# RMS-norm statistics of the two inner norms computed in a four-quadrant token layout and broadcast back through PSUM, with the modulation row banks reassigned

A Trainium2 kernel in raw Bass, reviewed for correctness before it was run.

## The reference

~~~python
import jax, jax.numpy as jnp
from jax import lax
import numpy as np
D_MODEL = 1024
BATCH = 1
SEQ = 256
DEPTH = 2
DEC_BATCH = 8
DEC_SEQ = 8
PAST_LEN = 2048
PAGE_SIZE = 128
MIX_WIDTH = D_MODEL
SGU_HEADS = 4
SGU_WIDTH = MIX_WIDTH // 2
SGU_HEAD_DIM = SGU_WIDTH // SGU_HEADS
CHUNK = 128
POOL_WINDOWS = (2, 4, 8, 16)
POOL_GROUPS = len(POOL_WINDOWS)
POOL_WIDTH = MIX_WIDTH - SGU_WIDTH
POOL_GROUP_DIM = POOL_WIDTH // POOL_GROUPS
POOL_BUF = max(POOL_WINDOWS) - 1
IN_WIDTH = 2 * SGU_WIDTH + POOL_WIDTH
D_FF = 7 * D_MODEL // 2
N_EXPERTS = 8
TOP_K = 2
N_DENSE = (DEPTH + 1) // 2
N_MOE = DEPTH // 2
EPS = 1e-6
kernel_name = 'hybrid_sgu_pool_adaln_decoder_step'
def rmsnorm(x, g):
    xf = x.astype(jnp.float32)
    xf = xf * lax.rsqrt(jnp.mean(xf * xf, axis=-1, keepdims=True) + EPS)
    return xf.astype(x.dtype) * g
def head_layernorm(v, g, b):
    B, L, _ = v.shape
    vf = v.astype(jnp.float32).reshape(B, L, SGU_HEADS, SGU_HEAD_DIM)
    mu = jnp.mean(vf, axis=-1, keepdims=True)
    var = jnp.mean(jnp.square(vf - mu), axis=-1, keepdims=True)
    vn = ((vf - mu) * lax.rsqrt(var + EPS)).reshape(B, L, SGU_WIDTH)
    return vn.astype(v.dtype) * g + b
def adaln_params(c, w, b):
    mod = jax.nn.silu(c) @ w + b
    return jnp.split(mod[:, None, :], 6, axis=-1)
def modulate(x, g, shift, scale):
    return rmsnorm(x, g) * (1 + scale) + shift
def chunk_sgu(u, v_raw, g, b, sgu_w, sgu_b, chunk):
    B, L, _ = v_raw.shape
    v = head_layernorm(v_raw, g, b)
    vc = v.reshape(B, L // chunk, chunk, SGU_HEADS, SGU_HEAD_DIM)
    mask = jnp.tril(jnp.ones((chunk, chunk), dtype=bool))
    w = jnp.where(mask[None], sgu_w[:, :chunk, :chunk], 0).astype(v.dtype)
    bias = sgu_b[:, :chunk].T[None, None, :, :, None]
    mixed = jnp.einsum('hts,bnshd->bnthd', w, vc) + bias
    y = u * mixed.reshape(B, L, SGU_WIDTH)
    return y, v
def pool_mix(buf, p, pos, pool_w, pool_scale):
    B, L, _ = p.shape
    xpad = jnp.concatenate([buf.astype(p.dtype), p], axis=1)
    cs = jnp.cumsum(xpad.astype(jnp.float32), axis=1)
    cs = jnp.concatenate([jnp.zeros((B, 1, POOL_WIDTH), jnp.float32), cs], axis=1)
    pf = p.astype(jnp.float32)
    outs = []
    for gi, win in enumerate(POOL_WINDOWS):
        lo, hi = gi * POOL_GROUP_DIM, (gi + 1) * POOL_GROUP_DIM
        wsum = cs[:, POOL_BUF + 1:, lo:hi] - cs[:, POOL_BUF + 1 - win:POOL_BUF + 1 - win + L, lo:hi]
        cnt = jnp.minimum(win, pos + 1).astype(jnp.float32)[None, :, None]
        outs.append(wsum / cnt - pf[:, :, lo:hi])
    d = jnp.concatenate(outs, axis=-1).astype(p.dtype).reshape(B, L, POOL_GROUPS, POOL_GROUP_DIM)
    y = jnp.einsum('blgc,gcd->blgd', d, pool_w).reshape(B, L, POOL_WIDTH) * pool_scale
    return y, xpad[:, -POOL_BUF:]
def swiglu(h, w1, w3, w2):
    return (jax.nn.silu(h @ w1) * (h @ w3)) @ w2
def moe_swiglu(h, router_w, w1, w3, w2):
    B, L, D = h.shape
    t = h.reshape(B * L, D)
    logits = (t @ router_w).astype(jnp.float32)
    top_v, top_i = lax.top_k(logits, TOP_K)
    gates = jax.nn.softmax(top_v, axis=-1)
    out = jnp.zeros((B * L, D), jnp.float32)
    for e in range(N_EXPERTS):
        w_e = jnp.sum(jnp.where(top_i == e, gates, 0.0), axis=-1)
        out = out + w_e[:, None] * swiglu(t, w1[e], w3[e], w2[e]).astype(jnp.float32)
    return out.astype(h.dtype).reshape(B, L, D)
def setup_inputs(seed: int = 0) -> dict:
    key = jax.random.key(seed)
    ks = jax.random.split(key, 32)
    f32 = jnp.float32
    nrm = lambda k, shape, s: jax.random.normal(k, shape, f32) * s
    gain = lambda k, shape: 1.0 + nrm(k, shape, 0.02)
    return {
        'x_prompt': nrm(ks[0], (BATCH, SEQ, D_MODEL), 1.0),
        'x_sample': nrm(ks[1], (DEC_BATCH, DEC_SEQ, D_MODEL), 1.0),
        'state_pool': nrm(ks[2], (DEPTH, DEC_BATCH, POOL_BUF, POOL_WIDTH), 1.0),
        'c_prompt': nrm(ks[3], (BATCH, D_MODEL), 1.0),
        'c_sample': nrm(ks[4], (DEC_BATCH, D_MODEL), 1.0),
        'norm1_g': gain(ks[5], (DEPTH, D_MODEL)),
        'norm2_g': gain(ks[6], (DEPTH, D_MODEL)),
        'ada_w': nrm(ks[7], (DEPTH, D_MODEL, 6 * D_MODEL), 0.5 * D_MODEL ** -0.5),
        'ada_b': nrm(ks[8], (DEPTH, 6 * D_MODEL), 0.02),
        'w_in': nrm(ks[9], (DEPTH, D_MODEL, IN_WIDTH), D_MODEL ** -0.5),
        'v_norm_g': gain(ks[10], (DEPTH, SGU_WIDTH)),
        'v_norm_b': nrm(ks[11], (DEPTH, SGU_WIDTH), 0.02),
        'sgu_w': nrm(ks[12], (DEPTH, SGU_HEADS, CHUNK, CHUNK), CHUNK ** -0.5),
        'sgu_b': 1.0 + nrm(ks[13], (DEPTH, SGU_HEADS, CHUNK), 0.1),
        'pool_w': nrm(ks[14], (DEPTH, POOL_GROUPS, POOL_GROUP_DIM, POOL_GROUP_DIM), POOL_GROUP_DIM ** -0.5),
        'pool_scale': 1.0 + nrm(ks[15], (DEPTH, POOL_WIDTH), 0.1),
        'branch_a_g': gain(ks[16], (DEPTH, SGU_WIDTH)),
        'branch_b_g': gain(ks[17], (DEPTH, POOL_WIDTH)),
        'w_out': nrm(ks[18], (DEPTH, MIX_WIDTH, D_MODEL), MIX_WIDTH ** -0.5),
        'ffn_w1': nrm(ks[19], (N_DENSE, D_MODEL, D_FF), D_MODEL ** -0.5),
        'ffn_w3': nrm(ks[20], (N_DENSE, D_MODEL, D_FF), D_MODEL ** -0.5),
        'ffn_w2': nrm(ks[21], (N_DENSE, D_FF, D_MODEL), D_FF ** -0.5),
        'router_w': nrm(ks[22], (N_MOE, D_MODEL, N_EXPERTS), D_MODEL ** -0.5),
        'moe_w1': nrm(ks[23], (N_MOE, N_EXPERTS, D_MODEL, D_FF), D_MODEL ** -0.5),
        'moe_w3': nrm(ks[24], (N_MOE, N_EXPERTS, D_MODEL, D_FF), D_MODEL ** -0.5),
        'moe_w2': nrm(ks[25], (N_MOE, N_EXPERTS, D_FF, D_MODEL), D_FF ** -0.5),
        'final_g': gain(ks[26], (D_MODEL,)),
    }
def reference(x_prompt, x_sample, state_pool, c_prompt, c_sample, norm1_g, norm2_g, ada_w, ada_b,
              w_in, v_norm_g, v_norm_b, sgu_w, sgu_b, pool_w, pool_scale, branch_a_g, branch_b_g,
              w_out, ffn_w1, ffn_w3, ffn_w2, router_w, moe_w1, moe_w3, moe_w2, final_g):
    pos_p = jnp.arange(x_prompt.shape[1], dtype=jnp.int32)
    pos_s = PAST_LEN + jnp.arange(x_sample.shape[1], dtype=jnp.int32)
    buf_p0 = jnp.zeros((x_prompt.shape[0], POOL_BUF, POOL_WIDTH), x_prompt.dtype)
    def run_layer(l, x, c, buf, pos, chunk):
        sh1, sc1, gt1, sh2, sc2, gt2 = adaln_params(c, ada_w[l], ada_b[l])
        h = modulate(x, norm1_g[l], sh1, sc1)
        z = h @ w_in[l]
        u = jax.nn.gelu(z[..., :SGU_WIDTH])
        v_raw = jax.nn.gelu(z[..., SGU_WIDTH:2 * SGU_WIDTH])
        p = z[..., 2 * SGU_WIDTH:]
        ya, v = chunk_sgu(u, v_raw, v_norm_g[l], v_norm_b[l], sgu_w[l], sgu_b[l], chunk)
        yb, new_buf = pool_mix(buf, p, pos, pool_w[l], pool_scale[l])
        mix = jnp.concatenate([rmsnorm(ya, branch_a_g[l]), rmsnorm(yb, branch_b_g[l])], axis=-1) @ w_out[l]
        x = x + gt1 * mix
        h = modulate(x, norm2_g[l], sh2, sc2)
        if l % 2 == 0:
            f = swiglu(h, ffn_w1[l // 2], ffn_w3[l // 2], ffn_w2[l // 2])
        else:
            f = moe_swiglu(h, router_w[l // 2], moe_w1[l // 2], moe_w3[l // 2], moe_w2[l // 2])
        x = x + gt2 * f
        return x, new_buf, v
    xp, xs = x_prompt, x_sample
    bufs_p, bufs_s, vs_p, vs_s = [], [], [], []
    for l in range(DEPTH):
        xp, bp, vp = run_layer(l, xp, c_prompt, buf_p0, pos_p, CHUNK)
        xs, bs, vsm = run_layer(l, xs, c_sample, state_pool[l], pos_s, x_sample.shape[1])
        bufs_p.append(bp)
        bufs_s.append(bs)
        vs_p.append(vp[:, -CHUNK:])
        vs_s.append(vsm)
    y_prompt = rmsnorm(xp, final_g)
    y_sample = rmsnorm(xs, final_g)
    pool_state_prompt = jnp.stack(bufs_p, axis=0)
    pool_state_sample = jnp.stack(bufs_s, axis=0)
    chunk_v_prompt = jnp.stack(vs_p, axis=0)
    chunk_v_sample = jnp.stack(vs_s, axis=0)
    return (y_prompt, y_sample, pool_state_prompt, pool_state_sample, chunk_v_prompt, chunk_v_sample)
_drawn_inputs = setup_inputs
def setup_inputs(seed=0):
    import zlib
    import numpy as np
    out = dict(_drawn_inputs(seed))
    spreads = {}
    factors = {'norm2_g': 3.449,
     'v_norm_g': 2.907,
     'v_norm_b': 2.82,
     'branch_a_g': 6.145,
     'branch_b_g': 6.316,
     'final_g': 2.777}
    for name, (base, spread) in spreads.items():
        noise = np.random.default_rng([zlib.crc32(name.encode()), seed]).standard_normal(out[name].shape)
        drawn = base * np.exp(spread * noise) if base else spread * noise
        out[name] = __import__('jax').numpy.asarray(drawn.astype(out[name].dtype))
    for name, factor in factors.items():
        out[name] = (out[name] * factor).astype(out[name].dtype)
    return out
~~~

## The kernel before

This version passed the check below.

Parts that the change does not touch are left out, as marked.

~~~python
from contextlib import ExitStack
import numpy as np
import concourse.bass as bass
import concourse.mybir as mybir
F32 = mybir.dt.float32
F32R = mybir.dt.float32r
I32 = mybir.dt.int32
U32 = mybir.dt.uint32
ALU = mybir.AluOpType
ACT = mybir.ActivationFunctionType
AX = mybir.AxisListType
P = 128
D = 1024
KD = D // P
DEPTH = 2
NP_TOK = 256
NSEQ = 8
TS = 8
NS_TOK = NSEQ * TS
T = NP_TOK + NS_TOK
VBLK = (0, P, T - P)
BLK = [P, P, NS_TOK]
NBLK = len(BLK)
ROWS = 1 + NSEQ
NMOD = 6 * KD
QROWS = 32
H = 4
HALF = 512
BUF = 15
WIN = (2, 4, 8, 16)
PADP = 16
DFF = 3584
B = 512
KB = B // P
NSTEP = DFF // B
E = 8
EPS = 1e-6
NV = 84
R_N1, R_N2, R_ADAB, R_PS, R_AG, R_BG, R_FG = 0, 8, 16, 64, 68, 72, 76
RAW = 6
SPL = 3
EXTRA_MAX = 4
NI = E + EXTRA_MAX
AHEAD = 2
PAD = 4
N_IN, N_OUT, N_FFN = 6, 4, 6 * NSTEP
GROUP_COLS = 4 * B
GROUPS = [(0, 0, 4), (0, 0, 4), (0, 1, 8), (0, 2, 4), (0, 2, 4), (1, 0, 8), (1, 1, 8), (1, 2, 8)]
GROUP_AT = [sum(n for _, _, n in GROUPS[:g]) for g in range(len(GROUPS) + 1)]
FIRST_A, FIRST_B = 0, 1
SELF_A, SELF_B = [2, 6], [3, 7]
GATE2, NEXT = 4, 5
CHUNK = {SELF_B[0]: 4, GATE2: 5}
IN_ORDER = [[(0, 0), (0, 1), (1, 0), (1, 1), (0, 2), (1, 2)], [(0, 0), (1, 0), (0, 1), (1, 1), (0, 2), (1, 2)]]
FIRST_MIXER = [("ada", 4), ("in", 0, 2), ("ada", 4), ("in", 0, 2), ("ada", 4), ("in", 0, 1), ("ada", 4), ("in", 0, 1),
               ("ada", 4), ("out", 0, N_OUT)]
NEXT_MIXER = [("in", 1, 1), ("ada", 6), ("in", 1, 1), ("ada", 2)] + [("in", 1, 1), ("ada", 2)] * 4 + [("out", 1, N_OUT)]
PARTS = FIRST_MIXER + [("ffn", 0, 2), ("ada", 10), ("ffn", 0, 1), ("ada", 2), ("ffn", 0, N_FFN - 3)] + NEXT_MIXER
OUT_ORDER = [(1, 1), (1, 0), (0, 0), (0, 1)]
POOL_BANK = [1, 2, 3, 2]
LAST_BANK = [(0, 1), (6, 7), (2, 5)]
XS_BANK, XS_BANK0, LOGIT_BANK, RANK_BANK, IDX_BANK = (6, 7), (3, 7), 3, 7, 5
ROW_BANK = [6, 7, 7, 7, 6, 7, 7, 7]
TURN_BANK = [5, 7, 5, 1, 4, 5, 5, 5]
KIND = []
START, START_S = {}, {}
n_plain = n_split = 0
for part in PARTS:
    if part[0] == "ada":
        for _ in range(part[1]):
            KIND.append((True, n_plain))
            n_plain += 1
    else:
        START.setdefault(part[0:2], len(KIND))
        START_S.setdefault(part[0:2], n_split)
        for _ in range(part[2]):
            KIND.append((False, n_split))
            n_split += 1
U_OF_PLAIN = [u for u, (plain, _) in enumerate(KIND) if plain]
U_OF_SPLIT = [u for u, (plain, _) in enumerate(KIND) if not plain]
U_MOE, S_MOE = len(KIND), n_split
S_IN = [START_S["in", l] for l in range(DEPTH)]
S_OUT = [START_S["out", l] for l in range(DEPTH)]
S_FFN = START_S["ffn", 0]
U_FFN = U_OF_SPLIT[S_FFN + 4] - 4
def build_program(nc):
# ... lines 87 to 98 left out
    d = {n: nc.dram_tensor(f"in_{n}", s, F32, kind="ExternalInput").ap() for n, s in shapes.items()}
    d['tok_rows'] = nc.dram_tensor("tok_rows", (T, D), F32, kind="Internal").ap()
    d['slot_rows'] = nc.dram_tensor("slot_rows", (P, NBLK), F32, kind="Internal").ap()
    d['mod_rows'] = nc.dram_tensor("mod_rows", (3, KD * ROWS, P), F32, kind="Internal").ap()
    d['item_rows'] = nc.dram_tensor("item_rows", (NI * P, D), F32, kind="Internal").ap()
    o = [nc.dram_tensor(f"out_{i}", s, F32, kind="ExternalOutput").ap() for i, s in enumerate(out_shapes)]
    with ExitStack() as ctx:
        write_program(nc, ctx, d, o)
def write_program(nc, ctx, d, o):
    def sb(name, shape, dt=F32):
        return ctx.enter_context(nc.sbuf_tensor(name, shape, dt))
    def sem(name):
        return ctx.enter_context(nc.semaphore(name))
# ... lines 112 to 118 left out
    def views(name, dt, *phases):
# ... lines 120 to 122 left out
        for ph in phases:
# ... lines 124 to 127 left out
                if len(sh) == 2:
                    v = v.rearrange("p (a b) -> p a b", b=sh[1])
                elif len(sh) == 3:
                    v = v.rearrange("p (a b c) -> p a b c", b=sh[1], c=sh[2])
                got.append(v)
                at += n
            out.append(got)
        return out
    (h_hi, h_lo, g_hi, g_lo), (xs_hi, xs_lo, gt_hi, gt_lo, gt2_hi, gt2_lo, slot_sel, scale_row, shift_row) = views(
        "split", F32R,
        [(KD, T), (KD, T), (KB, T), (KB, T)],
        [(KD, P), (KD, P), (KB, P), (KB, P), (KB, P), (KB, P), (D,), (D,), (D,)])
    scale_row, shift_row = scale_row.bitcast(F32), shift_row.bitcast(F32)
    slot_row = scale_row[:, 0:NBLK * P]
    ey_hi, ey_lo = (v.rearrange("p k c -> p (k c)") for v in (xs_hi, xs_lo))
    x = sb("x", [P, KD, T])
    hf = sb("hf", [P, KD, T])
    sq = hf
    yb = hf[:, H:KD, :]
    rstd = sb("rstd", [P, T])
    stdt = rstd
    mod = sb("mod", [P, DEPTH, NMOD, ROWS])
    gain = sb("gain", [P, DEPTH, 2, KD, ROWS])
    modrow = sb("modrow", [P, B])
    cT = sb("cT", [P, KD, QROWS])
    ident = sb("ident", [P, P])
    ones = sb("ones", [P, P])
    below = sb("below", [P, P])
    iota = sb("iota", [P, P])
    eps = sb("eps", [P, 1])
    (vng, vnb, pw, gw, gs), (x_tok,) = views(
        "mix", F32, [(HALF,), (HALF,), (H, P), (DEPTH, H, P), (DEPTH, H, NS_TOK)], [(NBLK, D)])
    pp = sb("pp", [P, H, PADP + NP_TOK])
    sp_ = sb("sp_", [P, DEPTH, H, NSEQ, BUF + TS])
    rcnt = sb("rcnt", [P, H, PADP])
    first = sb("first", [P, H, PADP])
    pst = sb("pst", [P, HALF])
    g_bias = sb("g_bias", [P, H, P])
    v_stat = sb("v_stat", [P, NBLK * H, 6])
    v_std = sb("v_std", [P, NBLK * H])
    v_rstd = sb("v_rstd", [P, NBLK * H])
    smp = sb("smp", [P, 2, NS_TOK])
    rw = sb("rw", [P, KD, E])
# ... lines 171 to 237 left out
    NEWROWS = NS_TOK + BUF
    sps = hrow[:, 0:H * NEWROWS].rearrange("p (h t) -> p h t", t=NEWROWS)
    iota_i = rstd[:, 0:P].bitcast(I32)
    ps = ctx.enter_context(nc.psum_tensor("ps", [P, 8, 512], F32))
    raw_in = [sem(f"raw_in{i}") for i in range(RAW)]
# ... lines 243 to 254 left out
    zeroed = sem("zeroed")
    const = sem("const")
    c_zero = sem("c_zero")
    half_in = [sem(f"half_in{i}") for i in range(RAW)]
    pool_step = sem("pool_step")
    dve = sem("dve")
    act_c = sem("act_c")
    prep_tr = sem("prep_tr")
    prep_cp = sem("prep_cp")
    masked = sem("masked")
    row_out = sem("row_out")
    row_tr = sem("row_tr")
    mod_add = sem("mod_add")
    x_cp = sem("x_cp")
    x_new = sem("x_new")
    row_sq = sem("row_sq")
    diag_ready = sem("diag_ready")
    sq_ready = sem("sq_ready")
    sq_paired = sem("sq_paired")
    ssum = sem("ssum")
    std_ready = sem("std_ready")
    scaled = sem("scaled")
    sampled = sem("sampled")
    affine = sem("affine")
    hhi = sem("hhi")
    h_ready = sem("h_ready")
    u_out = sem("u_out")
    v_out = sem("v_out")
    p_out = sem("p_out")
    v_var = sem("v_var")
    v_sd = sem("v_sd")
    v_done = sem("v_done")
    win_s = sem("win_s")
    d_done = sem("d_done")
    gate_mm = sem("gate_mm")
    ya_done = sem("ya_done")
    pool_mm = sem("pool_mm")
    yb_done = sem("yb_done")
    st_tr = sem("st_tr")
    st_cp = sem("st_cp")
    stored = sem("stored")
    v_stored = sem("v_stored")
    f_silu = sem("f_silu")
# ... lines 298 to 367 left out
    N_C, N_VEC, N_X = 2, 8, 3
# ... lines 369 to 504 left out
    def _(gp):
# ... lines 506 to 550 left out
        for l in range(DEPTH):
# ... lines 552 to 569 left out
            for k in range(0, H, 2):
                gp.wait_ge(sq_ready, 12 * l + k // 2 + 1)
                g.tensor_tensor(uT[:, k, :], uT[:, k, :], uT[:, k + 1, :], ALU.add).then_inc(sq_paired, 1)
            gp.wait_ge(v_done, l + 1)
# ... lines 574 to 587 left out
        for k in range(0, KD, 2):
            gp.wait_ge(x_new, 2 * KD // 2 + k // 2 + 1)
            g.tensor_tensor(xs_scaled[:, k:k + 2, :].rearrange("p k (b t) -> p k b t", t=TS),
                            x[:, k:k + 2, NP_TOK:T].rearrange("p k (b t) -> p k b t", t=TS),
# ... lines 592 to 660 left out
    def _(act):
# ... lines 662 to 685 left out
        def ada_rows(g):
            act.wait_ge(plain_used, GROUP_AT[g + 1])
            if g >= 1:
                act.wait_ge(row_tr, g)
            a.activation(modrow[:], ps[:, ROW_BANK[g], :], ACT.Copy).then_inc(row_out, 1)
        def std(n, bank, width):
            act.wait_ge(ssum, n + 1)
            a.activation(stdt[:], ps[:, bank, 0:T], ACT.Sqrt, scale=1.0 / width, bias=eps[:]).then_inc(std_ready, 1)
        def first_std():
            act.wait_ge(x_in, 16 * N_X)
            for b in range(NBLK):
                n = BLK[b]
                if b:
                    act.wait_ge(row_sq, b)
                a.activation(x_sq[0:n, 0:D], xtok[0:n, b, :], ACT.Square,
                             accum_out=v_mv[0:n, b, 0:1]).then_inc(row_sq, 1)
            act.wait_ge(row_sq, NBLK)
            act.wait_ge(zeroed, 1)
            a.activation(v_std[:, 0:2], v_mv[:, 0:2, 0], ACT.Sqrt, scale=1.0 / D, bias=eps[:])
            a.activation(v_std[0:NS_TOK, 2:3], v_mv[0:NS_TOK, 2, 0:1], ACT.Sqrt, scale=1.0 / D,
                         bias=eps[0:NS_TOK]).then_inc(std_ready, 1)
        def norm_std(l, which):
            n = 2 * l + which
            for k in range(0, KD, 2):
                if n == 1 and k == 0:
                    hi_to(S_FFN + 2)
                if n == 2 and k == 0:
                    a.activation(etop[:, 0:1], eps[:], ACT.Sqrt)
                    hi_to(S_IN[1] + 1)
                act.wait_ge(x_new, 4 * (n - 1) + k // 2 + 1)
                a.activation(sq[:, k:k + 2, :], x[:, k:k + 2, :], ACT.Square).then_inc(sq_ready, 1)
            std(4 * l + 3 * which, 0, D)
        def norm_affine(l, which):
            n = 2 * l + which
            for b in range(KD // 2):
                if l and b == 2:
                    hi_to(S_IN[1] + 2)
                act.wait_ge(scaled, 4 * n + b + 1)
                for k in (2 * b, 2 * b + 1):
                    a.activation(hf[:, k, 0:NP_TOK], hf[:, k, 0:NP_TOK], ACT.Identity,
                                 scale=gain[:, l, which, k, 0:1],
                                 bias=mod[:, l, 3 * KD * which + k, 0:1]).then_inc(affine, 1)
                act.wait_ge(sampled, 4 * (n - 1) + b + 1)
                act.wait_ge(affine, 8 * (n - 1) + 2 * b + 2)
                a.activation(h_hi[:, 2 * b:2 * b + 2, 0:T], hf[:, 2 * b:2 * b + 2, :], ACT.Copy).then_inc(hhi, 1)
        def first_hi(b0):
            for b in range(b0, b0 + 2):
                act.wait_ge(scaled, b + 1)
                a.activation(h_hi[:, 2 * b:2 * b + 2, 0:T], hf[:, 2 * b:2 * b + 2, :], ACT.Copy).then_inc(hhi, 1)
        def mix_hi(l, k0, n_mix):
            for k in range(0, H, 2):
                act.wait_ge(mixed, n_mix + k // 2 + 1)
                a.activation(h_hi[:, k0 + k:k0 + k + 2, 0:T], hf[:, k0 + k:k0 + k + 2, :], ACT.Copy).then_inc(mixed_hi, 1)
        def yb_copy(l, gi):
            act.wait_ge(pool_mm, H * l + gi + 1)
            a.activation(yb[:, gi, :], ps[:, POOL_BANK[gi], 0:T], ACT.Copy,
                         scale=vec[:, l, R_PS + gi:R_PS + gi + 1]).then_inc(yb_done, 1)
        def p_copies(l, used):
            act.wait_ge(split_used, used)
# ... lines 745 to 756 left out
        def pool_norm(l):
            act.wait_ge(yb_done, H * (l + 1))
            for k in range(0, H, 2):
                a.activation(uT[:, k:k + 2, :], yb[:, k:k + 2, :], ACT.Square).then_inc(sq_ready, 1)
            act.wait_ge(v_var, l + 1)
            a.activation(v_std[:], v_mv[:, :, 1], ACT.Sqrt, bias=eps[:]).then_inc(v_sd, 1)
            std(4 * l + 1, 4, HALF)
            a.activation(etop[:, 0:1], eps[:], ACT.Gelu_apprx_tanh)
# ... lines 765 to 796 left out
        def mixer(l):
# ... lines 798 to 812 left out
            for k in range(0, H, 2):
                a.activation(sq[:, k:k + 2, :], uT[:, k:k + 2, :], ACT.Square).then_inc(sq_ready, 1)
            std(4 * l + 2, 0, HALF)
            mix_hi(l, 0, 4 * l + 2)
            hi_to(S_OUT[l] + N_OUT)
            if l == 0:
                hi_to(S_FFN + 1)
        def norm(l, which):
            norm_std(l, which)
            norm_affine(l, which)
# ... lines 823 to 878 left out
        act.wait_ge(tok_sq, NBLK)
        a.activation(tok_sb[:], tok_ss[:, 0, :], ACT.Identity, scale=1.0 / D, bias=eps[:]).then_inc(tok_sq, 1)
        for b in range(NBLK):
            tok_square(b, 1)
        for b in range(NBLK):
            n = BLK[b]
            act.wait_ge(tok_sq, NBLK + 2 + b)
            a.activation(tok_sd[0:n, b:b + 1], tok_ss[0:n, 1, b:b + 1], ACT.Sqrt, scale=1.0 / D,
                         bias=tok_sb[0:n, b:b + 1]).then_inc(tok_std, 1)
        act.wait_ge(s_mm, 1)
        a.activation(s_tok[:, 0, :], ps[:, 7, 0:E], ACT.Copy).then_inc(s_cp, 1)
        a.activation(s_tok[0:NS_TOK, 1, :], ps[0:NS_TOK, 7, E:2 * E], ACT.Copy).then_inc(s_cp, 1)
        act.wait_ge(tok_rec, 1)
        for half in range(2):
            cols = slice(half * HALF, (half + 1) * HALF)
            for b in range(NBLK):
                n = BLK[b]
                act.wait_ge(xg_done, half * NBLK + b + 1)
                a.activation(htok[0:n, b, cols], htok[0:n, b, cols], ACT.Copy,
                             scale=tok_rs[0:n, b:b + 1]).then_inc(xg_scaled, 1)
        for b in range(NBLK):
            n = BLK[b]
# ... lines 901 to 905 left out
        a.activation(etop[:], dtop[:], ACT.Exp).then_inc(exp_done, 1)
        a.activation(v_std[:, 0:1], eps[:], ACT.Silu).then_inc(y_cp, 1)
        def xs_split_hi(n, banks=XS_BANK):
            for half in range(2):
# ... lines 910 to 963 left out
        def y_norm(b):
# ... lines 965 to 968 left out
            a.activation(y_sd[0:n, b:b + 1], y_ss[0:n, b:b + 1], ACT.Sqrt, scale=1.0 / D,
                         bias=eps[0:n]).then_inc(y_std, 1)
        for b in range(NBLK):
            y_norm(b)
    @block.vector
    def _(ve):
# ... lines 975 to 1003 left out
        for k in range(KD):
            ve.wait_ge(prep_tr, 2 + k)
            v.tensor_copy(x[:, k, :], ps[:, 2 + k % 2, 0:T]).then_inc(x_cp, 1)
        ve.wait_ge(std_ready, 1)
        v.reciprocal(v_rstd[:, 0:2], v_std[:, 0:2])
        step(v.reciprocal(v_rstd[0:NS_TOK, 2:3], v_std[0:NS_TOK, 2:3]))
# ... lines 1010 to 1024 left out
        def ada_add(g):
            ve.wait_ge(row_tr, g + 1)
            l, part, _ = GROUPS[g]
            chunks = slice(2 * KD * part, 2 * KD * (part + 1))
            biases = vec[:, l, R_ADAB + 2 * KD * part:R_ADAB + 2 * KD * (part + 1)]
            if g in CHUNK:
                rows = ps[:, TURN_BANK[g], :].rearrange("p (m q h r) -> p q h m r", m=4, q=2, h=2)[:, :, :, :, 0:ROWS]
                out = mod[:, l, KD * CHUNK[g]:KD * (CHUNK[g] + 1), :].rearrange("p (h m) r -> p h m r", h=2)
                bias = vec[:, l, R_ADAB + KD * CHUNK[g]:R_ADAB + KD * (CHUNK[g] + 1)].rearrange("p (h m) -> p h m", h=2)
                step(v.tensor_tensor(out, rows[:, 0], bias.unsqueeze(3).to_broadcast([P, 2, 4, ROWS]), ALU.add))
                v.tensor_tensor(out, out, rows[:, 1], ALU.add).then_inc(mod_add, 1)
                return
            if g > FIRST_B:
                rows = ps[:, TURN_BANK[g], :].rearrange("p (m j r) -> p j m r", m=4, j=4)[:, :, :, 0:ROWS]
                v.tensor_tensor(mod[:, l, chunks, :].rearrange("p (j m) r -> p j m r", m=4), rows,
                                biases.rearrange("p (j m) -> p j m", m=4).unsqueeze(3).to_broadcast([P, 4, 4, ROWS]),
                                ALU.add).then_inc(mod_add, 1)
                return
            rows = ps[:, TURN_BANK[g], :].rearrange("p (m q c r) -> p q c m r", m=4, q=2, c=2)
            out = mod[:, l, chunks, :].rearrange("p (c h m) r -> p h c m r", c=2, h=2)[:, g]
            bias = biases.rearrange("p (c h m) -> p h c m", c=2, h=2)[:, g]
            step(v.tensor_tensor(out, rows[:, 0, :, :, 0:ROWS], bias.unsqueeze(3).to_broadcast([P, 2, 4, ROWS]), ALU.add))
            v.tensor_tensor(out, out, rows[:, 1, :, :, 0:ROWS], ALU.add).then_inc(mod_add, 1)
        def first_gain(half):
            ve.wait_ge(mod_add, half + 1)
            k = 4 * half
            step(v.scalar_tensor_tensor(out=gain[:, 0, 0, k:k + 4], in0=mod[:, 0, KD + k:KD + k + 4, :], scalar=1.0,
                                        in1=vec[:, 0, R_N1 + k:R_N1 + k + 4].unsqueeze(2).to_broadcast([P, 4, ROWS]),
                                        op0=ALU.add, op1=ALU.mult))
        def ada_gain(l, which):
            ve.wait_ge(mod_add, (SELF_B[l] if which else NEXT) + 1)
            r = (R_N1, R_N2)[which]
            c = (3 * which + 1) * KD
            step(v.scalar_tensor_tensor(out=gain[:, l, which], in0=mod[:, l, c:c + KD, :], scalar=1.0,
                                        in1=vec[:, l, r:r + KD].unsqueeze(2).to_broadcast([P, KD, ROWS]),
                                        op0=ALU.add, op1=ALU.mult))
        def norm_rstd(l, which):
            ve.wait_ge(std_ready, 4 * l + 3 * which + 1)
            step(v.reciprocal(rstd[:], stdt[:]))
        def norm_scale(n, k):
            v.tensor_tensor(hf[:, k:k + 2, :], x[:, k:k + 2, :],
                            rstd[:].unsqueeze(1).to_broadcast([P, 2, T]), ALU.mult).then_inc(scaled, 1)
            ve.wait_ge(scaled, 4 * n + k // 2 + 1)
        def norm(l, which):
            n = 2 * l + which
            if n:
                norm_rstd(l, which)
            def scale_pair(b):
                k = 2 * b
                if n:
                    norm_scale(n, k)
                smp_v = hf[:, k:k + 2, NP_TOK:T].rearrange("p k (b t) -> p k b t", t=TS)
                gn = gain[:, l, which, k:k + 2, 1:ROWS].unsqueeze(3).to_broadcast([P, 2, NSEQ, TS])
                sh = mod[:, l, 3 * KD * which + k:3 * KD * which + k + 2, 1:ROWS].unsqueeze(3).to_broadcast(
                    [P, 2, NSEQ, TS])
                step(v.tensor_tensor(smp_v, smp_v, gn, ALU.mult))
                if n == 0:
                    for q in (k, k + 1):
                        v.tensor_scalar(hf[:, q, 0:NP_TOK], hf[:, q, 0:NP_TOK], gain[:, 0, 0, q, 0:1],
                                        mod[:, 0, q, 0:1], ALU.mult, ALU.add)
                v.tensor_tensor(smp_v, smp_v, sh, ALU.add).then_inc(sampled if n else scaled, 1)
            def lo_pair(b):
                k = 2 * b
# ... lines 1088 to 1090 left out
                else:
                    ve.wait_ge(scaled, b + 1)
                v.tensor_tensor(h_lo[:, k:k + 2, 0:T], hf[:, k:k + 2, :], h_hi[:, k:k + 2, 0:T].bitcast(F32),
                                ALU.subtract).then_inc(h_ready, 1)
# ... lines 1095 to 1161 left out
        def pooled(l):
# ... lines 1163 to 1181 left out
            ins.then_inc(d_done, 1)
        def branch_scale(l, n_std, src, k0, row):
            ve.wait_ge(std_ready, n_std)
            step(v.reciprocal(rstd[:], stdt[:]))
            for k in range(H):
# ... lines 1187 to 1189 left out
                if k % 2:
                    ins.then_inc(mixed, 1)
        def branch_lo(k0, n_mix):
            for k in range(0, H, 2):
                ve.wait_ge(mixed_hi, n_mix + k // 2 + 1)
                v.tensor_tensor(h_lo[:, k0 + k:k0 + k + 2, 0:T], hf[:, k0 + k:k0 + k + 2, :],
                                h_hi[:, k0 + k:k0 + k + 2, 0:T].bitcast(F32), ALU.subtract).then_inc(h_ready, 1)
        def mixer(l):
            lo_to(S_OUT[l] + 1)
# ... lines 1199 to 1231 left out
        def residual(l, mod_chunk, k, src):
# ... lines 1233 to 1236 left out
            if pairs[0]:
                ve.wait_ge(x_new, pairs[0])
            step(v.tensor_tensor(smp[:].rearrange("p k (b t) -> p k b t", t=TS),
                                 src[:, :, NP_TOK:T].rearrange("p k (b t) -> p k b t", t=TS),
                                 gt[:, :, 1:ROWS].unsqueeze(3).to_broadcast([P, 2, NSEQ, TS]), ALU.mult))
            v.tensor_tensor(x[:, k:k + 2, NP_TOK:T], x[:, k:k + 2, NP_TOK:T], smp[:], ALU.add).then_inc(x_new, 1)
            pairs[0] += 1
        def rows_half(half):
# ... lines 1245 to 1252 left out
        def project_out(l):
            s = S_OUT[l]
            lo_to(s + 4)
            for c in range(2):
# ... lines 1257 to 1262 left out
                for m in (0, 2):
# ... lines 1264 to 1267 left out
                    residual(l, 2 * KD, 4 * c + m, ps[:, 4 * c + m:4 * c + m + 2, :])
        ve.wait_ge(ssum, 1)
        for k in range(0, KD, 2):
            step(v.tensor_tensor(hf[:, k:k + 2, :], x[:, k:k + 2, :],
# ... lines 1272 to 1350 left out
        ve.wait_ge(tok_std, NBLK)
        v.reciprocal(tok_rs[:], tok_sd[:]).then_inc(tok_rec, 1)
        ve.wait_ge(tok_rec, 1)
        ve.wait_ge(log_mm, 1)
# ... lines 1355 to 1547 left out
    def _(pe):
        t_ = nc.tensor
        def mm3(out, a_hi, a_lo, b_hi, b_lo, first_, last_):
            t_.matmul(out, a_hi, b_hi, start=first_, stop=False)
            t_.matmul(out, a_hi, b_lo, start=False, stop=False)
            return t_.matmul(out, a_lo, b_hi, start=False, stop=last_)
        def warm(n):
            for _ in range(n):
                t_.matmul(ps[:, 7, 0:P], ones[:], ones[:], start=True, stop=True)
        pe.wait_ge(const, 1)
        warm(5)
# ... lines 1559 to 1561 left out
        ins.then_inc(prep_tr, 1)
        def ada(g, i0, i1):
            n_units = GROUPS[g][2]
            for i in range(i0, i1):
                if i == 0 and g > FIRST_B:
                    pe.wait_ge(row_out, GATE2 if g == NEXT else g)
                u = U_OF_PLAIN[GROUP_AT[g] + i]
                pe.wait_ge(raw_in[u % RAW], 16 * (u // RAW + 1))
                if g <= FIRST_B:
                    pe.wait_ge(half_in[u % RAW], 16 * (u // RAW + 1))
                for j in range(4):
                    k = 2 * i + j // 2 if n_units == 4 else i
                    ins = t_.matmul(ps[QROWS * j:QROWS * (j + 1), ROW_BANK[g], :], cT[:, k, :], raw[:, u % RAW, j, :],
                                    start=(i == 0), stop=(i == n_units - 1))
                ins.then_inc(plain_used, 1)
        def ada_tr(g):
            pe.wait_ge(row_out, g + 1)
            if g >= 1:
                pe.wait_ge(mod_add, g)
            for m in range(4):
                ins = t_.transpose(ps[:, TURN_BANK[g], m * P:(m + 1) * P], modrow[:, m * P:(m + 1) * P], ident[:])
            ins.then_inc(row_tr, 1)
        def sum_squares(n_sq, k0, k1, bank):
            for k in range(k0, k1):
                if k % 2 == 0:
                    pe.wait_ge(sq_ready, n_sq + (k - k0) // 2 + 1)
                ins = t_.matmul(ps[:, bank, 0:T], ones[:], sq[:, k, :], start=(k == k0), stop=(k == k1 - 1))
            ins.then_inc(ssum, 1)
        warm(10)
        def sum_pairs(n, bank):
            for k in range(0, H, 2):
                pe.wait_ge(sq_paired, n + k // 2 + 1)
                ins = t_.matmul(ps[:, bank, 0:T], ones[:], uT[:, k, :], start=(k == 0), stop=(k == H - 2))
            ins.then_inc(ssum, 1)
        pe.wait_ge(x_in, 16 * N_X)
        for k in range(KD):
            if k >= 2:
                pe.wait_ge(x_cp, k - 1)
            for b in range(NBLK):
                n = BLK[b]
                ins = t_.transpose(ps[:, 2 + k % 2, b * P:b * P + n], xtok[0:n, b, k * P:(k + 1) * P], ident[0:n, 0:n])
            ins.then_inc(prep_tr, 1)
        pe.wait_ge(prep_cp, 1)
        ada(FIRST_A, 0, 2)
        pe.wait_ge(vec_in, 16 * N_VEC)
        for l in range(DEPTH):
            ins = t_.transpose(ps[:, 1, l * NV:(l + 1) * NV], vrow[:, l, :], ident[0:NV, 0:NV])
        ins.then_inc(prep_tr, 1)
        pe.wait_ge(diag_ready, 1)
        for b in range(NBLK):
            n = BLK[b]
            ins = t_.matmul(ps[:, 0, b * P:b * P + n], ones[0:n, :], diag[0:n, b, 0:n], start=True, stop=True)
        ins.then_inc(ssum, 1)
        ada(FIRST_A, 2, 4)
        pe.wait_ge(prep_cp, 2)
        ada_tr(FIRST_A)
# ... lines 1618 to 1667 left out
        def project_in_first():
# ... lines 1669 to 1690 left out
            pe.wait_ge(lo_ready, s + 3)
            p_pass(1, wl, h_hi, False, True).then_inc(split_used, 1)
            w = unit(s + 3)
            buffer_tr(0)
# ... lines 1695 to 1759 left out
        def project_in_next():
# ... lines 1761 to 1764 left out
            for j in range(2, N_IN):
                if j == 3 or j == 5:
                    ada(SELF_B[1], 2 * j - 6, 2 * j - 4)
                if j == 2:
                    pe.wait_ge(mod_add, SELF_A[1] + 1)
                if j == 3:
                    pe.wait_ge(p_out, 4)
# ... lines 1772 to 1801 left out
        def mix_pool(l, gi):
            dj, djs = (wb, wsb) if gi % 2 == 0 else (wa, wsa)
            out = ps[:, POOL_BANK[gi], :]
            t_.matmul(out[:, 0:NP_TOK], pw[:, gi, :], dj[:, gi, PADP:], start=True, stop=True)
            t_.matmul(out[:, NP_TOK:T], pw[:, gi, :], djs[:, gi, :, BUF:], start=True, stop=True).then_inc(pool_mm, 1)
        def mod_rows():
            pe.wait_ge(gain_ready, 1)
# ... lines 1809 to 1825 left out
        def x_transpose(b, k):
            n = BLK[b]
            return t_.transpose(ps[0:n, 4 * (k // KB) + b, (k % KB) * P:(k % KB + 1) * P], x[:, k, b * P:b * P + n],
                                ident[:])
        def sample_logits(k0, k1):
            for k in range(k0, k1):
                if k % 2 == 0:
                    pe.wait_ge(xs_scale, k // 2 + 1)
                t_.matmul(ps[0:NS_TOK, LOGIT_BANK, 2 * E:3 * E], xs_scaled[:, k, :], rw[:, k, :], start=False, stop=False)
        def block_logits(b, k0, k1):
            for k in range(k0, k1):
                ins = t_.matmul(ps[:, LOGIT_BANK, b * E:(b + 1) * E], x[:, k, b * P:(b + 1) * P], rwg[:, k, :],
                                start=(k == 0 and b == 0), stop=(k == KD - 1 and b == 1))
            return ins
        def logits(k0, k1):
            block_logits(0, k0, k1)
            sample_logits(k0, k1)
            return block_logits(1, k0, k1)
        def first_rows(part):
            if part == 0:
                pe.wait_ge(x_new, KD + 2)
            if part < NBLK:
                for k in range(KB):
# ... lines 1849 to 1856 left out
        def project_out(l):
# ... lines 1858 to 1861 left out
            else:
                pe.wait_ge(mod_add, SELF_A[0] + 1)
                pe.wait_ge(row_out, SELF_B[0] + 1)
            for q, (r, c) in enumerate(OUT_ORDER):
                wh, wl = unit(s + q)
                if q == 1:
                    pe.wait_ge(std_ready, 4 * l + 3)
                    pe.wait_ge(mod_add, SELF_B[l] + 1)
                pe.wait_ge(h_ready, 12 * l + (6 if r else 8))
                def product(k, m):
                    kk = r * KB + k
                    mc = slice(m * P, (m + 1) * P)
                    out = ps[:, 4 * c + m, 0:T]
                    t_.matmul(out, wh[:, k, mc], h_hi[:, kk, 0:T], start=(r == 1 and k == 0), stop=False)
                    t_.matmul(out, wh[:, k, mc], h_lo[:, kk, 0:T], start=False, stop=False)
                    return t_.matmul(out, wl[:, k, mc], h_hi[:, kk, 0:T], start=False, stop=(r == 0 and k == KB - 1))
                if q < N_OUT - 1:
                    for k in range(KB):
                        if q == 0 and k == 3:
                            pe.wait_ge(ya_done, l + 1)
                            if l == 0:
                                ada_tr(SELF_B[0])
                            sum_squares(12 * l + 2, 0, H, 0)
                        for m in range(4):
                            ins = product(k, m)
                else:
                    for m in range(4):
                        for k in range(KB):
                            if l and m > 1:
                                first_rows(KB * (m - 2) + k)
                            ins = product(k, m)
                        if m == 1:
                            ins.then_inc(half_out, 1)
                ins.then_inc(split_used, 1)
        project_in_first()
        mixer(0)
        project_out(0)
        pe.wait_ge(x_new, 2)
        sum_squares(4, 0, KD, 0)
        pe.wait_ge(x_new, 4)
        ada(GATE2, 0, 4)
        ada(NEXT, 0, 2)
        def up(wh, wl, r, bank0, fresh=False, turn=None):
            for k in range(KB):
                kk = r * KB + k
                if turn is not None and k == 2:
                    ada(turn, 6, 8)
                if turn is not None and k == 3:
                    ada_tr(turn)
                if fresh:
                    pe.wait_ge(h_ready, 8 + kk // 2 + 1)
                for m in range(4):
                    mc = slice(m * P, (m + 1) * P)
                    out = ps[:, bank0 + m, 0:T]
                    t_.matmul(out, wh[:, k, mc], h_hi[:, kk, 0:T], start=(kk == 0), stop=False)
                    t_.matmul(out, wh[:, k, mc], h_lo[:, kk, 0:T], start=False, stop=False)
                    ins = t_.matmul(out, wl[:, k, mc], h_hi[:, kk, 0:T], start=False, stop=(kk == KD - 1))
            ins.then_inc(split_used, 1)
        def down(wh, wl, bank0, gh=g_hi, gl=g_lo):
            for k in range(KB):
                for m in range(4):
                    mc = slice(m * P, (m + 1) * P)
                    out = ps[:, bank0 + m, 0:T]
                    t_.matmul(out, wh[:, k, mc], gh[:, k, :], start=(k == 0), stop=False)
# ... lines 1926 to 1928 left out
        def ffn_unit(j, per):
            pe.wait_ge(lo_ready, per + (S_FFN + 4 + j + 1))
            sl = (S_FFN + 4 + j) % SPL
            return w_hi[:, sl], w_lo[:, sl]
        for j in range(4):
            if j == 2:
                pe.wait_ge(mod_add, NEXT + 1)
            if j == 1:
                ada_tr(GATE2)
                ada(NEXT, 2, 6)
            if j == 0:
                by_pairs(1, unit(S_FFN), 0)
# ... lines 1941 to 1953 left out
                up(*ffn_unit(j, per), j % 2, 4 * (j // 2))
            ffn_down(s)
            pe.wait_ge(f_silu, s + 1)
            down(*ffn_unit(4, per), 0)
            pe.wait_ge(f_mul, s + 1)
            down(*ffn_unit(5, per), 4)
        pe.wait_ge(f_add, 13)
        pe.wait_ge(f_lo, 7)
        down(*unit(S_FFN + 40), 0, h_hi, h_lo)
        pe.wait_ge(f_add, 14)
        wh, wl = unit(S_FFN + 41)
        for m in range(4):
            mc = slice(m * P, (m + 1) * P)
            out = ps[:, 4 + m, 0:T]
            for k in range(KB):
                t_.matmul(out, wh[:, k, mc], h_hi[:, k, :], start=(k == 0), stop=False)
                t_.matmul(out, wh[:, k, mc], h_lo[:, k, :], start=False, stop=False)
                ins = t_.matmul(out, wl[:, k, mc], h_hi[:, k, :], start=False, stop=(k == KB - 1))
            if m == 1:
                ins.then_inc(half_down, 1)
        ins.then_inc(split_used, 1)
        sum_squares(8, 0, KD, 0)
        ada(SELF_A[1], 0, 6)
        project_in_next()
        mixer(1)
        project_out(1)
        pe.wait_ge(x_new, KD + 3)
        for b in range(2):
            for k in range(KB, KB + 2):
                x_transpose(b, k)
        logits(KB, KB + 2)
        pe.wait_ge(x_new, KD + 4)
        for b in range(NBLK):
            for k in range(KB + 2 if b < 2 else KB, KD):
                ins = x_transpose(b, k)
            ins.then_inc(xtok_tr, 1)
        t_.matmul(ps[:, 7, 0:E], ident[0:ROWS, 0:1].to_broadcast([ROWS, P]), s_rows[0:ROWS], start=True, stop=True)
        t_.matmul(ps[0:NS_TOK, 7, E:2 * E], s_sel[0:ROWS], s_rows[0:ROWS], start=True,
                  stop=True).then_inc(s_mm, 1)
        logits(KB + 2, KD).then_inc(log_mm, 1)
        def keep_busy(bank, n):
            for _ in range(n):
                t_.matmul(ps[:, bank, 0:T], ident[:], x[:, 0, 0:T], start=True, stop=True)
        pe.wait_ge(s_cp, 2)
        keep_busy(RANK_BANK, 3)
        pe.wait_ge(chosen_r, 1)
        last = slice(0, NS_TOK)
        ranks = ps[:, RANK_BANK, 2 * P:2 * P + (NBLK + 1) * E]
        t_.matmul(ranks, ones[:], upto[:].rearrange("p b e -> p (b e)"), start=True, stop=False)
        t_.matmul(ranks[:, 0:2 * E], below[:], chosen[:, 0:2, :].rearrange("p b e -> p (b e)"), start=False, stop=False)
        t_.matmul(ranks[:, 2 * E:3 * E], below[last, :], chosen[last, 2, :], start=False, stop=False)
        t_.matmul(ranks[:, 3 * E:4 * E], ones[last, :], chosen[last, 2, :], start=False, stop=True).then_inc(rank_mm, 1)
        keep_busy(LOGIT_BANK, 1)
        pe.wait_ge(oh0_ready, 1)
# ... lines 2008 to 2115 left out
~~~

## The change

The norm before the FFN and the norm that opens the second layer spend ScalarE and VectorE time on a full-width square root and reciprocal of 128 identical rows. The change splits the 320 tokens into four ranges of 80 and sums each range into its own 32-partition quadrant, so the square root and reciprocal run over 80 columns. Four one-row matmuls then spread the result to all partitions in PSUM, and the scaling reads it there. The matmuls of the modulation groups fill TensorE's waits, and two groups move to bank 4 so they can start one residual pair earlier.

~~~diff
--- before.py
+++ after.py
@@ -23,8 +23,10 @@
 NBLK = len(BLK)
 ROWS = 1 + NSEQ
 NMOD = 6 * KD
 QROWS = 32
+TQ = T // 4
+NORM_BANK = 5
 H = 4
 HALF = 512
 BUF = 15
 WIN = (2, 4, 8, 16)
@@ -59,9 +61,9 @@
 OUT_ORDER = [(1, 1), (1, 0), (0, 0), (0, 1)]
 POOL_BANK = [1, 2, 3, 2]
 LAST_BANK = [(0, 1), (6, 7), (2, 5)]
 XS_BANK, XS_BANK0, LOGIT_BANK, RANK_BANK, IDX_BANK = (6, 7), (3, 7), 3, 7, 5
-ROW_BANK = [6, 7, 7, 7, 6, 7, 7, 7]
+ROW_BANK = [6, 7, 7, 7, 4, 7, 4, 7]
 TURN_BANK = [5, 7, 5, 1, 4, 5, 5, 5]
 KIND = []
 START, START_S = {}, {}
 n_plain = n_split = 0
@@ -145,8 +147,9 @@
     sq = hf
     yb = hf[:, H:KD, :]
     rstd = sb("rstd", [P, T])
     stdt = rstd
+    rstd_q = rstd[:, 0:TQ]
     mod = sb("mod", [P, DEPTH, NMOD, ROWS])
     gain = sb("gain", [P, DEPTH, 2, KD, ROWS])
     modrow = sb("modrow", [P, B])
     cT = sb("cT", [P, KD, QROWS])
@@ -272,8 +275,10 @@
     sq_ready = sem("sq_ready")
     sq_paired = sem("sq_paired")
     ssum = sem("ssum")
     std_ready = sem("std_ready")
+    rstd_ready = sem("rstd_ready")
+    rstd_spread = sem("rstd_spread")
     scaled = sem("scaled")
     sampled = sem("sampled")
     affine = sem("affine")
     hhi = sem("hhi")
@@ -713,9 +718,10 @@
                     a.activation(etop[:, 0:1], eps[:], ACT.Sqrt)
                     hi_to(S_IN[1] + 1)
                 act.wait_ge(x_new, 4 * (n - 1) + k // 2 + 1)
                 a.activation(sq[:, k:k + 2, :], x[:, k:k + 2, :], ACT.Square).then_inc(sq_ready, 1)
-            std(4 * l + 3 * which, 0, D)
+            act.wait_ge(ssum, 4 * l + 3 * which + 1)
+            a.activation(rstd_q, ps[:, NORM_BANK, 0:TQ], ACT.Sqrt, scale=1.0 / D, bias=eps[:]).then_inc(std_ready, 1)
         def norm_affine(l, which):
             n = 2 * l + which
             for b in range(KD // 2):
                 if l and b == 2:
@@ -1059,12 +1065,13 @@
                                         in1=vec[:, l, r:r + KD].unsqueeze(2).to_broadcast([P, KD, ROWS]),
                                         op0=ALU.add, op1=ALU.mult))
         def norm_rstd(l, which):
             ve.wait_ge(std_ready, 4 * l + 3 * which + 1)
-            step(v.reciprocal(rstd[:], stdt[:]))
+            v.reciprocal(rstd_q, rstd_q).then_inc(rstd_ready, 1)
+            ve.wait_ge(rstd_spread, 2 * l + which)
         def norm_scale(n, k):
             v.tensor_tensor(hf[:, k:k + 2, :], x[:, k:k + 2, :],
-                            rstd[:].unsqueeze(1).to_broadcast([P, 2, T]), ALU.mult).then_inc(scaled, 1)
+                            ps[:, NORM_BANK, P:P + T].unsqueeze(1).to_broadcast([P, 2, T]), ALU.mult).then_inc(scaled, 1)
             ve.wait_ge(scaled, 4 * n + k // 2 + 1)
         def norm(l, which):
             n = 2 * l + which
             if n:
@@ -1586,8 +1593,23 @@
                 if k % 2 == 0:
                     pe.wait_ge(sq_ready, n_sq + (k - k0) // 2 + 1)
                 ins = t_.matmul(ps[:, bank, 0:T], ones[:], sq[:, k, :], start=(k == k0), stop=(k == k1 - 1))
             ins.then_inc(ssum, 1)
+        def sum_ranges(n_sq, k0, k1):
+            for k in range(k0, k1):
+                if k % 2 == 0:
+                    pe.wait_ge(sq_ready, n_sq + k // 2 + 1)
+                for j in range(4):
+                    ins = t_.matmul(ps[QROWS * j:QROWS * (j + 1), NORM_BANK, 0:TQ], ones[:, 0:QROWS],
+                                    sq[:, k, j * TQ:(j + 1) * TQ], start=(k == 0), stop=(k == KD - 1))
+            return ins
+        def spread_ranges(n):
+            pe.wait_ge(rstd_ready, n)
+            for j in range(4):
+                row = slice(QROWS * j, QROWS * j + 1)
+                ins = t_.matmul(ps[:, NORM_BANK, P + j * TQ:P + (j + 1) * TQ], ones[row, :], rstd_q[row, :],
+                                start=True, stop=True)
+            ins.then_inc(rstd_spread, 1)
         warm(10)
         def sum_pairs(n, bank):
             for k in range(0, H, 2):
                 pe.wait_ge(sq_paired, n + k // 2 + 1)
@@ -1895,12 +1917,15 @@
                 ins.then_inc(split_used, 1)
         project_in_first()
         mixer(0)
         project_out(0)
-        pe.wait_ge(x_new, 2)
-        sum_squares(4, 0, KD, 0)
-        pe.wait_ge(x_new, 4)
-        ada(GATE2, 0, 4)
+        pe.wait_ge(x_new, 3)
+        sum_ranges(4, 0, KD - 2)
+        ada(GATE2, 0, 1)
+        sum_ranges(4, KD - 2, KD).then_inc(ssum, 1)
+        ada(GATE2, 1, 2)
+        spread_ranges(1)
+        ada(GATE2, 2, 4)
         ada(NEXT, 0, 2)
         def up(wh, wl, r, bank0, fresh=False, turn=None):
             for k in range(KB):
                 kk = r * KB + k
@@ -1971,10 +1996,15 @@
                 ins = t_.matmul(out, wl[:, k, mc], h_hi[:, k, :], start=False, stop=(k == KB - 1))
             if m == 1:
                 ins.then_inc(half_down, 1)
         ins.then_inc(split_used, 1)
-        sum_squares(8, 0, KD, 0)
-        ada(SELF_A[1], 0, 6)
+        pe.wait_ge(x_new, KD - 1)
+        sum_ranges(8, 0, KD - 2)
+        ada(SELF_A[1], 0, 1)
+        sum_ranges(8, KD - 2, KD).then_inc(ssum, 1)
+        ada(SELF_A[1], 1, 2)
+        spread_ranges(2)
+        ada(SELF_A[1], 2, 6)
         project_in_next()
         mixer(1)
         project_out(1)
         pe.wait_ge(x_new, KD + 3)
~~~

## The check

The check is the build for the chip, then a run in the instruction-level simulator with its race detector on. The run must end, and the outputs must be finite and agree with the reference within bounds. The ways it can end:

A. it passes
B. a data race: two accesses to the same memory (SBUF, PSUM or DRAM) that nothing orders, a PSUM bank conflict among them
C. a semaphore race: a wait that different increments can meet, or an increment or clear that is not ordered with a wait and can change what the wait sees
D. deadlock or hang: instructions wait on each other for ever, whether the build finds the cycle, the simulator stops, or the run times out
E. NaN or inf turns up in an output or on the way
F. wrong values: finite, but they differ from the reference by more than the check allows
G. a read of memory that was never written or still holds another tile's data, or an access out of bounds
H. the build refuses the kernel: no space, an operand or instruction that the hardware rules do not allow, or a check of the builder such as low-precision accumulation
I. the chip stops the program with an error

## The review, before the run

**Row-tile writes in `spread_ranges` (least trusted).** Four matmuls take `ones[row, :]` and `rstd_q[row, :]` at partitions 0, 32, 64 and 96. Each has K=1 and writes all 128 partitions of bank 5, with nothing between them. The Trainium skill's PSUM page says TensorE writes from different row tiles into one bank and quadrant can collide at four or more fp32 columns; these have 80. On silicon this is a real hazard. A detector that treats TensorE as one in-order queue sees disjoint columns and no race. One that models row tiles reports a bank conflict. No line of code closes this.

**Build rules.** Row start 96 with K=1 is a legal tile position by the TensorE page. The quadrant outputs of `sum_ranges` have the form `ada` already uses (K=128, M=32, output at 32j). Columns end at 128+320=448, below 512. `norm_scale` has a single PSUM input.

**Written bits.** `start=(k == 0)` clears one quadrant per j, so the four sums stay independent. Interleaved `ada` matmuls go to bank 4. The spread's four `start=True` writes clear bits but not data, and none accumulates.

**Semaphore counts.**
- `ssum`: the new increments are the 4th and 5th; ACT waits for `4 * l + 3 * which + 1` = 4 and 5.
- `std_ready`: still one increment per norm, waited at 4 and 5.
- `rstd_ready` and `rstd_spread`: one increment per norm, waited at 1 and 2 on both sides.
- `sq_ready`: bases 4 and 8 give waits 5..8 and 9..12, matching ACT's squares.

**Bank 5 before use.** `x_new` ≥ 3, or `KD - 1` = 7, means the residual pair on banks 4 and 5 has been read. Pair 3 uses banks 6 and 7.

**Bank 5 during use.** ACT reads columns 0:80 after `ssum`. TensorE next writes bank 5 only after `rstd_ready`, which follows `std_ready`. In between it runs `ada(..., 1, 2)` in bank 4.

**Bank 5 after use.** `TURN_BANK` is 5 for `NEXT` and `SELF_A[1]`, so `ada_tr` overwrites the spread. It waits for `row_out` ≥ g+1. ACT's row copy needs the last `ada` units, and by its evident program order follows `norm_affine`, which waits for every `scaled`. In `up`, if called with `fresh`, the k=2 wait on `h_ready` 12 also comes before the k=3 transpose. The corresponding lines of `project_in_next` are not shown.

**Bank 4.** `ROW_BANK` and `TURN_BANK` are both 4 for `GATE2`, but `ada_tr` waits for the copy to `modrow`. FFN units j=0,1 use banks 0–3; j=2 waits for `mod_add` ≥ `NEXT + 1`. For `SELF_A[1]`, j=2 of the input projection waits for `mod_add`. The opening units must already avoid bank 5, so banks 0–3 are the natural reading.

**Bank 7.** The explicit `x_new` ≥ 4 wait is gone. `ada(NEXT, 0, 2)` now follows `sq_ready` ≥ 8, whose square waited for `x_new` ≥ 4. That is the same guarantee.

**SBUF reuse.** `sq` is `hf`. DVE overwrites it only after `std_ready`, hence after the last sum. ACT's later write of `stdt` follows TensorE's read of `rstd_q` through `rstd_spread` and `scaled`. The in-place reciprocal is ordered by `std_ready` before and `rstd_ready` after.

**Deadlock.** TensorE reaches `spread_ranges` after two modulation units. Their raw slots were last held by the first two output units in layer 0 and by FFN units 37 and 38 at the second site, all already split. DVE waits for `rstd_spread` only after releasing `rstd_ready`, so there is no cycle.

**Numerics.** Row 32j holds range j's reciprocal, and its columns go to P+80j, which restores token order over 320 columns. Sums, scale and eps are unchanged. The spread multiplies by 1.0 in fp32, the same kind of broadcast as the first norm's `diag` product. Every PSUM element read was written.

Only the row-tile question stays open. Everything else closes on visible waits or on the old kernel's bank use.

Chances: A 56%, B 25%, C 1%, D 3%, E 1%, F 3%, G 2%, H 8%, I 1%.

Forecast: A.

## The result

The version failed with a data race.

~~~text
PsumBankConflict: PSUM bank conflict (core 0): PE WRITE(ps) and the earlier PE WRITE(ps) both use PSUM bank 5, partitions 0-31, and nothing orders them: the earlier instruction is PE instruction #707 and engine PE is only synchronized with PE instructions through #702. PSUM collision: two Tensor Engine matmuls from different row tiles (stationary operands at SBUF partitions 0 and 32, tiling mode 32x128) write the same PSUM bank quadrant (partitions 0-127 and 0-127) without ordering. The PE array runs different row tiles of one tiling mode concurrently; on trn2 this is NRT error 1004 (PSUM_COLLISION) at 4 or more fp32 columns per matmul and silently wrong sums at 1-2 columns. Order the two with a semaphore wait, or put them on different banks. (neuron-cc's scheduler fences such pairs, in a pass concourse does not run; Tile serializes the accesses to each PSUM bank.)
Prior Instruction I-3851 :  PE Matmult wait:S[rstd_ready]>=1 out=[dt.float32@ps_set+2688:[[4096, 128], [1, 80]]] in=[dt.float32@rstd_set:[[320, 1], [1, 80]], dt.float32@ones_set:[[128, 1], [1, 128]]] start_tensor_calc=True stop_tensor_calc=True tile_size=(32, 128) tile_position=(0, 0) 
Current Instruction I-3852 :  PE Matmult out=[dt.float32@ps_set+2768:[[4096, 128], [1, 80]]] in=[dt.float32@rstd_set+10240:[[320, 1], [1, 80]], dt.float32@ones_set+4096:[[128, 1], [1, 128]]] start_tensor_calc=True stop_tensor_calc=True tile_size=(32, 128) tile_position=(32, 0) 
~~~

## The repair

A later version passed the same check. Against the failing version:

~~~diff
--- before.py
+++ after.py
@@ -1599,21 +1599,20 @@
                 if k % 2 == 0:
                     pe.wait_ge(sq_ready, n_sq + k // 2 + 1)
                 for j in range(4):
                     ins = t_.matmul(ps[QROWS * j:QROWS * (j + 1), NORM_BANK, 0:TQ], ones[:, 0:QROWS],
                                     sq[:, k, j * TQ:(j + 1) * TQ], start=(k == 0), stop=(k == KD - 1))
             return ins
         def spread_ranges(n):
             pe.wait_ge(rstd_ready, n)
             for j in range(4):
-                row = slice(QROWS * j, QROWS * j + 1)
-                ins = t_.matmul(ps[:, NORM_BANK, P + j * TQ:P + (j + 1) * TQ], ones[row, :], rstd_q[row, :],
-                                start=True, stop=True)
+                row = ident[:, QROWS * j:QROWS * j + 1].to_broadcast([P, P])
+                ins = t_.matmul(ps[:, NORM_BANK, P + j * TQ:P + (j + 1) * TQ], row, rstd_q, start=True, stop=True)
             ins.then_inc(rstd_spread, 1)
         warm(10)
         def sum_pairs(n, bank):
             for k in range(0, H, 2):
                 pe.wait_ge(sq_paired, n + k // 2 + 1)
                 ins = t_.matmul(ps[:, bank, 0:T], ones[:], uT[:, k, :], start=(k == 0), stop=(k == H - 2))
             ins.then_inc(ssum, 1)
         pe.wait_ge(x_in, 16 * N_X)
         for k in range(KD):
~~~

## Why

The fault is in `spread_ranges`. Its loop takes `row = slice(QROWS * j, QROWS * j + 1)` and issues `t_.matmul(ps[:, NORM_BANK, P + j * TQ:P + (j + 1) * TQ], ones[row, :], rstd_q[row, :]`. Both operands of trip j therefore occupy one partition, 0, 32, 64 or 96, and the matmul contracts over K=1. The start partition sets the row tile, so the four trips fall in four different row tiles of the PE array. Each output covers all 128 partitions of bank 5.

The message matches the first two trips of the first call. I-3851 waits for `S[rstd_ready]>=1`, which is `spread_ranges(1)`. Its output offset is 2688 = 5·512 + 128, so j=0, at `tile_position=(0, 0)`. I-3852 writes at 2768 = 2688 + 80, so j=1. Its inputs start at `rstd_set+10240` = 32·320 and `ones_set+4096` = 32·128, both partition 32, at `tile_position=(32, 0)`.

Both have `tile_size=(32, 128)`, so they are two row tiles of one tiling mode, and the array may run them at once. The only wait in the function stands before the loop. Nothing separates trip 1 from trip 0, and the tool finds that "engine PE is only synchronized with PE instructions through #702" while the earlier write is #707. Disjoint columns do not help, because the conflict is per bank and quadrant.

By the same reading, j=1 against j=2, j=2 against j=3, and the second call have the same fault. The run stopped at the first pair, so those were not run.

`sum_ranges` is different. Its contraction spans all 128 partitions, and its four outputs go to four different quadrants through `ps[QROWS * j:QROWS * (j + 1), NORM_BANK, 0:TQ]`. The `ada` matmuls already had that shape in the version that passed.

The repair changes only the matmul in `spread_ranges`. The stationary operand becomes `ident[:, QROWS * j:QROWS * j + 1].to_broadcast([P, P])` and the moving operand the whole `rstd_q`. Each matmul now contracts over 128 partitions from partition 0, so all four use the full row extent of the array and no two lie in different row tiles.

The value is unchanged. Assuming `ident` is the identity its name and its use in transposes imply, its column 32j is one at partition 32j and zero elsewhere, so every output row is row 32j of `rstd_q`. The other 127 products are zero times a finite number, because `sum_ranges` fills all four quadrants and the square root and reciprocal run over all 128 partitions.

This is a cure: the concurrent row tiles are gone, rather than hidden from the check. Every changed line in the repair belongs to it. The bank assignments, the waits, the `ada` interleaving and `sum_ranges` stayed as they were and passed, so none of them had to change. Semaphore waits between the trips, or one bank per trip, are the remedies the tool names; neither was run.

The evidence does not settle whether any value would have been wrong in the failing version, since the run ended at the conflict.

## On a chip

Yes: by the Trainium skill's PSUM page ("PSUM — Partial Sum Buffer"), writes from different row tiles of one tiling mode into the same bank and quadrant were measured on trn2 to raise PSUM_COLLISION, status 1004, at four or more fp32 columns, and each of these writes has 80. That rests on the page and the tool message; this kernel was not run on a chip.

## The review in hindsight

The review named the cause exactly, as the place of least trust, but forecast A and gave B 25%. The step that went wrong is the weight given to "A detector that treats TensorE as one in-order queue sees disjoint columns and no race", which is true only of such a detector. It weighed two imagined detectors where the hazard itself was already established: rows 0, 32, 64 and 96, 128 output partitions, one bank, 80 columns, no wait between trips. It also wrote "No line of code closes this", and then forecast a pass with that suspicion open.

The code offered a further sign. In the parts of the passing kernel that are shown, every matmul's contraction operands start at partition 0: `ones[0:n, :]`, `ones[last, :]`, `below[last, :]`, `s_sel[0:ROWS]`. So the shown code gave no evidence that the checker tolerates several row tiles. The remark that the spread is "the same kind of broadcast as the first norm's `diag` product" holds for the arithmetic only; that product always starts at partition 0.

The rest held: the counts, bank order and reuse it called safe passed unchanged in the repaired version.

## What to carry to other kernels

When a change slices a matmul's contraction operands at partitions 32, 64 or 96, write down each matmul's row tile, bank and output quadrants. Two different row tiles of one tiling mode that write one bank and quadrant need a wait that covers the earlier matmul or an explicit drain between them, or different banks, even on one engine and with disjoint columns. To broadcast single rows, a one-hot stationary column over all 128 partitions keeps every matmul in one row extent; check then that every partition of the moving operand is written and finite.
